# A change to a kernel

A Trainium2 kernel in raw Bass. Each change is traced through the code before it is run; then its result is given, and at the end why.

## The inputs

From the reference program:

~~~python
D_MODEL = 1024
BATCH = 1
SEQ = 256
DEPTH = 2
GRID_W = 64
CTX_LEN = 256
N_MOD = 6
NORM_EPS = 1e-6
NEG_INF = -1e30
ROPE_BASE = 10000.0
Q_BLOCK = 128
A_HEAD_DIM = 64
A_HEADS = D_MODEL // (2 * A_HEAD_DIM)
A_WIDTH = A_HEADS * A_HEAD_DIM
WIN_ROWS_MAX = 8
WIN_COLS = 16
B_WIDTH = D_MODEL // 2
B_CONV = 31
C_WIDTH = D_MODEL // 2
C_CONV = 3
D_QK_DIM = 64
D_V_DIM = 2 * D_QK_DIM
D_HEADS = D_MODEL // (4 * D_QK_DIM)
D_QK_COLS = D_HEADS * 2 * D_QK_DIM
D_WIDTH = D_HEADS * D_V_DIM
EVEN_IN = 3 * A_WIDTH + 2 * B_WIDTH
EVEN_OUT = A_WIDTH + B_WIDTH
ODD_IN = 3 * C_WIDTH + 2 * D_QK_COLS + D_WIDTH
ODD_OUT = C_WIDTH + D_WIDTH
N_GROUPS = 4
EXPERTS_PER_GROUP = 8
N_EXPERTS = N_GROUPS * EXPERTS_PER_GROUP
TOP_K = 2
D_EXPERT = D_MODEL // 4
N_EVEN = (DEPTH + 1) // 2
N_ODD = DEPTH // 2
kernel_name = "hybrid_natten_conformer_shortconv_diffattn_hmoe_dit"
_drawn_inputs = setup_inputs
def setup_inputs(seed: int = 0) -> dict:
    key = jax.random.key(seed)
    ks = iter(jax.random.split(key, 32))
    def nrm(shape, scale):
        return jax.random.normal(next(ks), shape, jnp.float32) * scale
    return {
        "x": nrm((BATCH, SEQ, D_MODEL), 1.0),
        "c": nrm((BATCH, D_MODEL), 1.0),
        "ctx": nrm((BATCH, CTX_LEN, D_MODEL), 1.0),
        "c_ctx": nrm((D_MODEL,), 1.0),
        "w_mod": nrm((DEPTH, D_MODEL, N_MOD * D_MODEL), D_MODEL ** -0.5),
        "b_mod": nrm((DEPTH, N_MOD * D_MODEL), 0.02),
        "norm_mix": 1.0 + nrm((DEPTH, D_MODEL), 0.05),
        "norm_ffn": 1.0 + nrm((DEPTH, D_MODEL), 0.05),
        "norm_final": 1.0 + nrm((D_MODEL,), 0.05),
        "even_w_in": nrm((N_EVEN, D_MODEL, EVEN_IN), D_MODEL ** -0.5),
        "even_w_out": nrm((N_EVEN, EVEN_OUT, D_MODEL), EVEN_OUT ** -0.5),
        "even_rpb": nrm((N_EVEN, A_HEADS, 2 * WIN_ROWS_MAX - 1, 2 * WIN_COLS - 1), 0.02),
        "even_dw": nrm((N_EVEN, B_CONV, B_WIDTH), B_CONV ** -0.5),
        "even_dw_b": nrm((N_EVEN, B_WIDTH), 0.01),
        "even_ln_g": 1.0 + nrm((N_EVEN, B_WIDTH), 0.05),
        "even_ln_b": nrm((N_EVEN, B_WIDTH), 0.01),
        "odd_w_in": nrm((N_ODD, D_MODEL, ODD_IN), D_MODEL ** -0.5),
        "odd_w_out": nrm((N_ODD, ODD_OUT, D_MODEL), ODD_OUT ** -0.5),
        "odd_conv": nrm((N_ODD, C_CONV, C_WIDTH), C_CONV ** -0.5),
        "odd_lambda": nrm((N_ODD, 4, D_QK_DIM), 0.1),
        "odd_subln": 1.0 + nrm((N_ODD, D_V_DIM), 0.05),
        "moe_wg": nrm((DEPTH, D_MODEL, N_GROUPS), D_MODEL ** -0.5),
        "moe_bg": nrm((DEPTH, N_GROUPS), 0.01),
        "moe_we": nrm((DEPTH, D_MODEL, N_EXPERTS), D_MODEL ** -0.5),
        "moe_be": nrm((DEPTH, N_EXPERTS), 0.01),
        "moe_w1": nrm((DEPTH, N_EXPERTS, D_MODEL, D_EXPERT), D_MODEL ** -0.5),
        "moe_w3": nrm((DEPTH, N_EXPERTS, D_MODEL, D_EXPERT), D_MODEL ** -0.5),
        "moe_w2": nrm((DEPTH, N_EXPERTS, D_EXPERT, D_MODEL), D_EXPERT ** -0.5),
    }
def setup_inputs(seed=0):
    import zlib
    import numpy as np
    out = dict(_drawn_inputs(seed))
    spreads = {}
    factors = {'even_rpb': 3.094, 'odd_subln': 2.754}
    for name, (base, spread) in spreads.items():
        noise = np.random.default_rng([zlib.crc32(name.encode()), seed]).standard_normal(out[name].shape)
        drawn = base * np.exp(spread * noise) if base else spread * noise
        out[name] = jnp.asarray(drawn.astype(out[name].dtype))
    for name, factor in factors.items():
        out[name] = (out[name] * factor).astype(out[name].dtype)
    return out
~~~

## The kernel

This version passes the check below. Parts that the changes do not touch are left out, as marked.

~~~python
from contextlib import ExitStack
import numpy as np
import concourse.bass as bass
from concourse import mybir
F32 = mybir.dt.float32
I32 = mybir.dt.int32
F16 = mybir.dt.float16
ALU = mybir.AluOpType
ACT = mybir.ActivationFunctionType
AX = mybir.AxisListType
P = 128
D = 1024
# ... lines 13 to 15 left out
NCH = D // P
GRID_W = 64
# ... lines 18 to 20 left out
A_HEADS = 8
# ... lines 22 to 25 left out
LAM_INIT = 0.8 - 0.6 * float(np.exp(-0.3))
GROUPS = 4
PER_GROUP = 8
EXPERTS = GROUPS * PER_GROUP
BLK = 256
RING = 12
SLOT = NCH * BLK
PER_LOOP = 4
CAP = 64
NBLK = TOK // CAP
SKIP = 2048
MOD_PER_LAYER = 6
BANKS = 8
C_ID, C_SWAP, C_TRI, C_ONE, C_REV, C_IOTA, C_VAL, C_POW, C_OFF = 0, 128, 256, 384, 512, 640, 704, 720, 752
# ... lines 40 to 42 left out
def constants():
# ... lines 44 to 63 left out
    place = np.stack([t // GRID_W, t % GRID_W]).astype(np.float32)
# ... lines 65 to 70 left out
UNITS = 2 * A_HEADS
# ... lines 72 to 77 left out
NORM_ORDER = [(1, 0, 3, 2), (3, 2, 1, 0), (1, 0, 3, 2), (1, 0), (1, 0)]
# ... lines 79 to 81 left out
def psum_plan():
    jobs = []
    def add(name, who, wide=1):
        jobs.append((name, who, wide))
# ... lines 86 to 121 left out
    for i, (what, b, _) in list(enumerate(EVEN_BLOCKS))[2:]:
# ... lines 123 to 129 left out
    for n in range(UNITS):
# ... lines 131 to 139 left out
        if n in COL_AFTER:
            add(("col",) + COL_AFTER[n], "dve")
    add(("OC", 3), "act")
    add(("mean",), "dve")
# ... lines 144 to 149 stand in the diff
    transposed(1, 3, 2)
    norm_and_logits(0, (3, 2))
# ... lines 152 to 159 stand in the diff
    def conv_halves(k):
# ... lines 161 to 196 left out
    plan, drained, last_of_bank, at = {}, {"act": 0, "dve": 0}, {}, 0
# ... lines 198 to 207 left out
def slots_before():
    at, n = {}, 0
    even = []
    for i in range(len(EVEN_BLOCKS)):
        even.append((("in0", i), 1))
# ... lines 213 to 235 stand in the diff
    plan = psum_plan()
    at = slots_before()
    ctx = ExitStack()
    with ctx:
        def sb(name, shape, dt=F32):
            return ctx.enter_context(nc.sbuf_tensor(name, shape, dt))
        def sem(name):
            return ctx.enter_context(nc.semaphore(name))
        X = sb("X", [P, 4, D])
        ring = sb("ring", [P, RING, SLOT])
        RH = sb("RH", [P, 4096])
# ... lines 247 to 254 stand in the diff
        craw = sb("craw", [P, 2, NCH])
# ... lines 256 to 266 stand in the diff
        ps = ctx.enter_context(nc.psum_tensor("ps", [P, BANKS, 512], F32))
        ident = const[:, C_ID:C_ID + P]
        swap = const[:, C_SWAP:C_SWAP + P]
        reverse = const[:, C_REV:C_REV + P]
        ones = const[:, C_ONE:C_ONE + P]
        iota = const[:, C_IOTA:C_IOTA + CAP]
# ... lines 273 to 285 left out
        GF = modrow[:, 0:4, :].rearrange("p v n -> p (v n)")
        chan_rows = RAB[:, 0:512]
        V = RAB[:, 0:2048].rearrange("p (t d) -> p t d", t=4)
        Y = RAB[:, 2048:4096].rearrange("p (c t) -> p c t", c=4)
        DP = RAB[:, 2048:4096].rearrange("p (n k) -> p n k", n=4)
        Z = RM[:, :].rearrange("p (c s t) -> p c s t", c=4, s=2)
        SQ = RM[:, 0:2048].rearrange("p (c t) -> p c t", c=4)
        SG = PR
# ... lines 294 to 305 stand in the diff
        XGX, YSX = RH[:, 3072:3584], RH[:, 3584:4096]
        XT = RT[:, 0:1024].rearrange("p (b j a s) -> p b j a s", b=2, j=4, a=2)
        XTX = RT[:, 1024:1536].rearrange("p (j a s) -> p j a s", j=4, a=2)
        SA = RT[0:CAP, 1536:2048].rearrange("p (b f) -> p b f", b=2)
        HID = RT[0:CAP, 2048:2560].rearrange("p (b f) -> p b f", b=2)
# ... lines 311 to 325 left out
        lam = small[:, 116:124]
        subln = small[:, 124:125]
        sublns = small[:, 125:126]
# ... lines 329 to 331 left out
        topw = small[:, 152:160].rearrange("p (t k) -> p t k", t=4)
# ... lines 333 to 336 left out
        def temp(at, *shape):
            n = int(np.prod(shape))
            names = "abcd"[:len(shape)]
            return RM[:, at:at + n].rearrange(f"p ({' '.join(names)}) -> p {' '.join(names)}",
                                              **{k: v for k, v in zip(names, shape)})
        logits = temp(0, 4, GROUPS + EXPERTS)
        chosen = RM[:, 144:208].bitcast(F16).rearrange("p (t e) -> p t e", t=4)
        first_choice, second_choice = temp(272, 4, EXPERTS), temp(400, 4, EXPERTS)
        masked, cand = temp(528, 4, EXPERTS), temp(656, 4, EXPERTS)
        choices, ranked = temp(272, 2, 4, EXPERTS), temp(528, 2, 4, EXPERTS)
        gcand, ghot = temp(912, 4, GROUPS), temp(928, 4, GROUPS)
        rarg = temp(960, 5, 4)
# ... lines 349 to 355 stand in the diff
        rows_of = PR[:, 1, 0:256].bitcast(F16).rearrange("p (n v e) -> p n v e", n=8, v=2)
        psum_full = sem("psum_full")
        act_drained = sem("act_drained")
# ... lines 359 to 365 stand in the diff
            sem(n) for n in ("ld_const", "ld_x", "ld_ctx", "ld_c", "ld_bmod", "ld_rows", "ld_grow",
                             "ld_lam", "ld_rot", "ld_final"))
# ... lines 368 to 374 left out
        x_normed = sem("x_normed")
# ... lines 376 to 381 left out
        ld_bias1 = {v: sem(f"ld_bias1_{v}") for v in range(MOD_PER_LAYER)}
        bias_ready = sem("bias_ready")
        max_ready = sem("max_ready")
# ... lines 385 to 390 left out
        h_stored = sem("h_stored")
        router_exp = sem("router_exp")
        router_max = sem("router_max")
# ... lines 394 to 400 stand in the diff
        xT_full, xT_ready = sem("xT_full"), sem("xT_ready")
# ... lines 402 to 414 left out
        lam_sums, lam_exp, lam_ready = sem("lam_sums"), sem("lam_exp"), sem("lam_ready")
# ... lines 416 to 428 left out
        h_before = [sum(norm_tiles[:k]) for k in range(6)]
        xu_mix = [8, 8 + 4 + 4]
        xu_moe = [8 + 4, 8 + 4 + 4 + 2]
        def hT_drained(eng, k):
            last = NORM_ORDER[k][-1]
            drained(eng, "hT", k, last, 0)
            drained(eng, "hT", k, last, 1)
# ... lines 436 to 439 left out
        def full(eng, *name):
            eng.wait_ge(psum_full, plan[name]["full"])
            return bank_of(name)
# ... lines 443 to 448 stand in the diff
            word = eng.value_load(extra_i[0:1, l, i:i + 1] if isinstance(i, int) else
                                  extra_i[0:1, l, bass.ds(i, 1)], min_val=0, max_val=4095)
            return [(word >> (3 * q)) & 7 for q in range(PER_LOOP)]
        def load_gate(eng, l, v):
            streams = (LATENT, CONTEXT)[:2 - l]
            eng.wait_ge(gate_stored[l, v], 16 * len(streams))
            for s in streams:
                eng.dma_start(G[:, s, :], gate_row[l, v][s:s + 1, :].broadcast_to([P, D])).then_inc(ld_gate[l, v], 16)
        def bias_row(eng, v):
            bias = A["b_mod"][1].rearrange("(v j n) -> v j n", j=4, n=BLK)
            for s in (LATENT, CONTEXT):
                eng.dma_start(modrow[s:P:32, v, :], bias[v]).then_inc(ld_bias1[v], 16)
                if v in (1, 4):
                    name = "norm_mix" if v == 1 else "norm_ffn"
                    eng.dma_start(grow[s:P:32, v // 4, :],
                                  A[name][1].rearrange("(j n) -> j n", n=BLK)).then_inc(ld_bias1[v], 16)
        def store_gate(eng, l, v):
            for s in (LATENT, CONTEXT)[:2 - l]:
                eng.dma_start(gate_row[l, v][s, :].rearrange("(j n) -> j n", n=BLK),
                              modrow[s:P:32, v, :]).then_inc(gate_stored[l, v], 16)
        def position_bias(eng, h):
            rpb = A["even_rpb"]
            rows, cols = rpb.shape[2:]
            for half, row in ((0, 5), (1, 4)):
                src = bass.AP(rpb.tensor, (h * rows + row) * cols + WIN_COLS - GRID_W,
                              [[1, GRID_W], [cols, 6], [1, GRID_W]])
                eng.dma_start(BIAS[64 * half:64 * half + 64, h % 4, :, :], src).then_inc(
                    ld_bias[h % 4], 16)
        def router_weights(eng, l):
            for a in (0, 1):
                half = slice(512 * a, 512 * (a + 1))
                eng.dma_start(WR[:, 4 * a:4 * a + 4, 0:GROUPS],
                              A["moe_wg"][l, half, :].rearrange("(c p) n -> p c n", p=P)).then_inc(ld_router[l], 16)
# ... lines 482 to 487 left out
        def chained(eng, semaphore):
            count = [0]
            def step(ins, wait=True):
                count[0] += 1
                ins.then_inc(semaphore, 1)
                if wait:
                    eng.wait_ge(semaphore, count[0])
# ... lines 495 to 498 left out
        def _(sp):
            sp.dma_start(const[:, :], A["consts"]).then_inc(ld_const, 16)
            slots_filled = [0]
            def load(halves):
                n = slots_filled[0]
                if n >= RING:
                    sp.wait_ge(ring_free, n - RING + 1)
                for dst, src in halves(ring[:, n % RING, :]):
                    sp.dma_start(dst, src).then_inc(landed[n % RING], 16)
# ... lines 508 to 526 left out
            def experts(l):
                base = at[f"moe{l}"]
                assert slots_filled[0] == base
                def weight(slot, landing, i, q, k):
                    e = i * PER_LOOP + q
                    one = slice(e, e + 1) if isinstance(e, int) else bass.ds(e, 1)
                    w = A[("moe_w1", "moe_w3", "moe_w2")[k]][l, one, :, :]
                    for a in (0, 1):
                        if k < 2:
                            src = w[:, 512 * a:512 * (a + 1), :].rearrange("e (p j) n -> p (e j n)", j=4)
                        else:
# ... lines 538 to 582 stand in the diff
            modulation(0, (1,))
            for i, (_, _, b) in enumerate(EVEN_BLOCKS):
                columns(A["even_w_in"][0], b, rows="tiles")
                if i == 0:
                    modulation(0, (0,))
                if i == 5:
                    drained(sp, "col", 0, 0)
                    bias_row(sp, 0)
                    bias_row(sp, 1)
# ... lines 592 to 594 left out
                    modulation(MOD_BEHIND[i][0], MOD_BEHIND[i][1:])
# ... lines 596 to 601 stand in the diff
            modulation(1, (0,))
            sp.wait_ge(max_ready, 2)
            for h in (4, 5):
                position_bias(sp, h)
            sp.wait_ge(gate_stored[0, 2], 32)
            bias_row(sp, 2)
            modulation(1, (1,))
            drained(sp, "col", 0, 3)
            bias_row(sp, 3)
            modulation(1, (3,))
            sp.wait_ge(max_ready, 6)
            for h in (6, 7):
                position_bias(sp, h)
            drained(sp, "col", 0, 4)
            bias_row(sp, 4)
            drained(sp, "mod", 0, 5)
# ... lines 618 to 630 stand in the diff
                    modulation(1, (5,))
# ... lines 632 to 641 left out
        def _(pe):
# ... lines 643 to 652 left out
            def free(k):
                free_due[0] += k
# ... lines 655 to 658 left out
            def slot(n):
                pe.wait_ge(landed[n % RING], 32 * (n // RING + 1))
# ... lines 661 to 679 left out
            def columns_of(l, v):
                bank = open_bank("col", l, v)
                if v in (1, 4):
                    pe.wait_ge(row_scale, 2 * l + (1 if v == 1 else 2))
                else:
                    drained(pe, "mod", l, v)
                pick = ident.rearrange("p (j k) -> p j k", j=4)[:, :, 0:2]
                for hf in (0, 1):
                    mm = pe.matmul(bank[:, 8 * hf:8 * hf + 8].rearrange("p (j s) -> p j s", j=4),
                                   modrow[:, v, P * hf:P * (hf + 1)], pick, start=True, stop=True)
                    freed(mm)
                close(mm)
# ... lines 692 to 769 left out
            def ranks(l):
                T = tiles_of[l]
                bank = open_bank("rank", l)
                pe.wait_ge(one_hot, l + 1)
                M, tri, every = chosen, zero_one[:, 0, :], zero_one[:, 1, :]
# ... lines 775 to 784 left out
            def slot_rows(l, part):
                T = tiles_of[l]
                n_blocks = T * P // CAP
# ... lines 788 to 801 left out
            def experts(l):
                n0, base = EXPERTS * l, at[f"moe{l}"]
# ... lines 804 to 806 left out
                def T(i, q, start=False):
                    n, b = i * PER_LOOP + (n0 + q), q % 2
                    pe.wait_ge(gathered[q % 4], (i + ((n0 + q) // 4 + 1)) * 16)
                    if not start:
                        pe.wait_ge(xT_ready, n - 1)
                    for j in range(4):
                        mm = pe.transpose(ps[:, b, P * j:P * (j + 1)], XG[:, q % 4, j:512:4], ident)
                        if j == 0:
# ... lines 815 to 826 stand in the diff
                def U(i, q, start=False):
# ... lines 828 to 862 left out
                def more(i, q, count):
                    w = [weight(i, q, k, wait=False) for k in (0, 1)]
                    bank = ps[:, 7, :]
                    with pe.If(count > 0):
                        with pe.Fori(0, count):
# ... lines 868 to 878 left out
                            for f in (0, 1):
                                mm = pe.transpose(bank[:, CAP * f:CAP * (f + 1)], HIDX[:, f:BLK:2],
                                                  ident[0:CAP, 0:CAP])
                            mm.then_inc(x_hidT_full, 1)
# ... lines 883 to 890 stand in the diff
                    Hd(i, q - 1)
                    U(i, q)
                    more(i, q, count)
                    used(i, q, (0, 1))
                    Dn(i, q - 1)
                    used(i, q - 1, (2,))
# ... lines 897 to 904 left out
                pe.wait_ge(extra_ready, l + 1)
                c = extra_counts(pe, l, 0)
                more(0, 0, c[0])
# ... lines 908 to 914 stand in the diff
                c = extra_counts(pe, l, LAST_GROUP)
                for q in range(PER_LOOP):
                    step(LAST_GROUP, q, c[q], ahead=(q < PER_LOOP - 1))
                Hd(LAST_GROUP, PER_LOOP - 1)
                Dn(LAST_GROUP, PER_LOOP - 1)
                used(LAST_GROUP, PER_LOOP - 1, (2,))
                pe.wait_ge(y_ready, n0 + EXPERTS)
# ... lines 922 to 1043 left out
                mm = pe.matmul(bank, ones, Y[:, ct, :], start=(ct == 0), stop=(ct == 3))
            close(mm)
# ... lines 1046 to 1051 stand in the diff
                mm = pe.matmul(bank, ones, SQ[:, ct, :], start=(ct == 0), stop=(ct == 3))
            close(mm)
# ... lines 1054 to 1116 left out
            def projected(what, b):
                w = slot(in1[what, b])
                tok = SEQ if what == "dq" else TOK
                for ft in (0, 1):
                    bank = open_bank(what, b, ft)
                    first = b == 0 and ft == 0
# ... lines 1123 to 1132 left out
            def conv_halves(n):
                for what, b, ft in CONV_WITH[n]:
                    w = slot(in1[what, b])
                    bank = open_bank(what, b, ft)
# ... lines 1137 to 1144 stand in the diff
            stream_T(CONTEXT)
# ... lines 1146 to 1200 left out
        def _(act):
# ... lines 1202 to 1220 left out
            def norm_tile(k, i):
                T = norm_tiles[k]
# ... lines 1223 to 1231 left out
            def squares_of(l, t, h):
                T, part = tiles_of[l], sumsq_parts[:, l, t, :]
                place = NORM_ORDER[1 + 2 * l].index(t)
# ... lines 1235 to 1489 left out
            for b in (0, 1):
                for f in (0, 1):
                    bank = full(act, "dv", b, f)
                    drain(V[:, 2 * f:2 * f + 2, BLK * b:BLK * (b + 1)], bank.rearrange("p (t n) -> p t n", t=2))
# ... lines 1494 to 1511 left out
            for g in (0, 1):
                drain(dT[:, 2 * g:2 * g + 2, :], full(act, "DT", g).rearrange("p (h q) -> p h q", h=2), ACT.Identity, scale=sublns)
            for h in (0, 1):
                squares_of(1, 1, h)
# ... lines 1516 to 1522 stand in the diff
            for i, t in enumerate(TILE_ORDER[2]):
                act.wait_ge(final_ready, i + 1)
                act.dma_start(A["out"][0, P * t:P * (t + 1), :], H[:, t, :]).then_inc(stored, 16)
        @block.vector
        def _(dve):
# ... lines 1528 to 1533 left out
            step(dve.tensor_copy(zero_one[:, 0, :], const[:, C_TRI:C_TRI + P]), wait=False)
            step(dve.tensor_copy(zero_one[:, 1, :], ones))
            def modulation(l, v):
# ... lines 1537 to 1542 left out
                if v in (1, 4):
                    drained(dve, "mod", l, v)
                    dve.scalar_tensor_tensor(out=modrow[:, v, :], in0=modrow[:, v, :], scalar=1.0,
                                             in1=grow[:, v // 4, :], op0=ALU.add, op1=ALU.mult).then_inc(row_scale, 1)
            def normed_tile(k, t):
                dve.wait_ge(norm_root, h_before[k] + NORM_ORDER[k].index(t) + 1)
                step(dve.reciprocal(rstd[:, k, t:t + 1], root[:, k, t:t + 1]))
                dve.tensor_scalar(H[:, t, :], X[:, t, :], rstd[:, k, t:t + 1], None, ALU.mult).then_inc(x_normed, 1)
            def final_tile(t):
                dve.wait_ge(norm_root, h_before[4] + NORM_ORDER[4].index(t) + 1)
                step(dve.reciprocal(rstd[:, 4, t:t + 1], root[:, 4, t:t + 1]))
                dve.wait_ge(ld_final, 16)
# ... lines 1555 to 1599 left out
            def first_of(best, hot, ts):
                n = ts.stop - ts.start
                c, every = cand[:, ts, :], [P, n, EXPERTS]
# ... lines 1603 to 1630 left out
            def route(l):
                T = tiles_of[l]
# ... lines 1633 to 1636 left out
                dve.tensor_tensor(rarg[:, 4, 0:T], emax2[:, 0:T], emax[:, 0:T], ALU.subtract).then_inc(router_max, 1)
                for k in (0, 1):
                    step(dve.tensor_tensor(rows_of[:, k * T:(k + 1) * T, :, :],
                                           choices[:, k, 0:T, :].unsqueeze(2).broadcast_to([P, T, 2, EXPERTS]),
                                           const[:, C_VAL + 8 * k:C_VAL + 8 * k + 2 * T].rearrange("p (t v) -> p t v", v=2)
                                           .unsqueeze(3).broadcast_to([P, T, 2, EXPERTS]), ALU.mult), wait=False)
                bank = full(dve, "rank", l)
                step(dve.tensor_tensor(ranked[:, :, 0:T, :], choices[:, :, 0:T, :],
                                       bank[:, 0:EXPERTS * T].rearrange("p (t e) -> p t e", t=T).unsqueeze(1)
                                       .broadcast_to([P, 2, T, EXPERTS]), ALU.mult), wait=False)
# ... lines 1647 to 1649 left out
                n_blocks = T * P // CAP
# ... lines 1651 to 1660 left out
                done(dve.tensor_scalar(idx[:, 0, :, :].rearrange("p v e -> p (v e)"), bank[:, 0:2 * EXPERTS],
                                       const[:, C_OFF:C_OFF + 1], None, ALU.add))
                for b in range(2, n_blocks):
# ... lines 1664 to 1688 stand in the diff
                n0 = EXPERTS * l
                def hidden(i, q):
                    n, b = i * PER_LOOP + (n0 + q), q % 2
                    dve.wait_ge(gate_ready, n + 1)
                    dve.tensor_tensor(HID[:, b, :], SA[:, b, :], ps[CAP:P, 2 + b, 0:BLK], ALU.mult).then_inc(hid_ready, 1)
# ... lines 1694 to 1698 left out
                def more(q, count):
                    bank = ps[:, 7, :]
                    with dve.If(count > 0):
                        with dve.Fori(0, count):
# ... lines 1703 to 1705 left out
                            dve.tensor_tensor(HIDX, SAX, bank[CAP:P, 0:BLK], ALU.mult).then_inc(x_hid_ready, 1)
# ... lines 1707 to 1713 left out
                dve.wait_ge(extra_ready, l + 1)
# ... lines 1715 to 1745 left out
            def columns_of(l, v):
                done(dve.tensor_copy(cols[:, 2 * l + v // 3, v % 3, :, :, :].rearrange("p h j s -> p (h j s)"),
                                     full(dve, "col", l, v)[:, 0:16]))
# ... lines 1749 to 1791 left out
            def maxima(n):
                ft, qt = n // 4, n % 4
                bank = full(dve, "S", n)
                if n >= 1:
                    dve.wait_ge(max_ready, n)
# ... lines 1797 to 1802 left out
                dve.tensor_scalar(nmax[:, 2 * n:2 * n + 2], small[:, 96:98], -1.0, None, ALU.mult).then_inc(max_ready, 1)
            def normalise(n):
# ... lines 1805 to 1809 left out
                step(dve.tensor_scalar(probs[:, 0, :], probs[:, 0, :], rsum[:, 0:1], None, ALU.mult), wait=False)
# ... lines 1811 to 1814 left out
            for n in range(UNITS):
# ... lines 1816 to 1821 left out
                if n in COL_AFTER:
                    columns_of(*COL_AFTER[n])
            bank = full(dve, "mean")
            for ct in range(4):
                ins = dve.scalar_tensor_tensor(out=Y[:, ct, :], in0=bank, scalar=-1.0 / 512, in1=Y[:, ct, :],
# ... lines 1827 to 1835 stand in the diff
                dve.tensor_tensor(Y[:, ct, :], Y[:, ct, :], SD, ALU.mult).then_inc(ln_scaled, 1)
            dve.wait_ge(ln_scaled, 4)
# ... lines 1838 to 1849 stand in the diff
                gated_half(0, 1, h)
            modulated(0, 3)
            modulated(0, 2)
            normed_tile(1, 1)
# ... lines 1854 to 1861 stand in the diff
            stream_T(LATENT)
# ... lines 1863 to 1870 left out
            dve.wait_ge(ld_rot, 16)
            stream_T(CONTEXT)
            def diff_maxima(n):
                banks = [full(dve, "DS", n, m) for m in (0, 1)]
                for m in (0, 1):
                    step(dve.tensor_reduce((m1, m2)[m], banks[m], AX.X, ALU.max), wait=False)
                step.sync()
                dve.tensor_scalar(nmax[:, 2 * n:2 * n + 2], small[:, 96:98], -1.0, None, ALU.mult).then_inc(max_ready, 1)
                dve.wait_ge(max_ready, UNITS + n + 1)
            def diff_normalise(n):
                drained(dve, "DS", n, 1)
                if n >= 1:
                    dve.wait_ge(probs_ready, UNITS + n)
                k, first, second = 2 * (n % 4), DP[:, 2 * (n % 2), :], DP[:, 2 * (n % 2) + 1, :]
                step(dve.reciprocal(rsum[:, 0:2], sums[:, k:k + 2]))
                step(dve.tensor_tensor(rsum[:, 2:3], rsum[:, 1:2], lam[:, 5:6], ALU.mult), wait=False)
# ... lines 1887 to 1953 left out
        def _(pool):
# ... lines 1955 to 1975 left out
            def experts(l):
# ... lines 1977 to 1983 left out
                def gather(i, q):
                    n = i * PER_LOOP + (n0 + q)
                    pool.wait_ge(xT_full, n - 3)
                    e = i * PER_LOOP + q
                    col = idx[:, 0, 0, e:e + 1] if isinstance(e, int) else idx[:, 0, 0, bass.ds(e, 1)]
                    pool.tensor_copy(GIDX[q % 4], col).then_inc(gidx_ready, 1)
                    pool.wait_ge(gidx_ready, n + 1 - PER_LOOP * (l + 1))
                    pool.sem_inc(pool_passed, 1)
                    pool.indirect_dma_start(out=XG[:, q % 4, :], out_offset=None, in_=hrow[l],
                                            in_offset=bass.IndirectOffsetOnAxis(ap=GIDX[q % 4], axis=0),
                                            bounds_check=2 * tokens[l] - 1, oob_is_err=False).then_inc(gathered[q % 4], 16)
                def scatter(i, q):
# ... lines 1996 to 1998 left out
                    col = idx[:, 0, 1, e:e + 1] if isinstance(e, int) else idx[:, 0, 1, bass.ds(e, 1)]
# ... lines 2000 to 2035 left out
                def ahead(i, q, count):
                    with pool.If(count > 0):
                        fetch(i * PER_LOOP + q, 0)
                def more(i, q, count):
                    with pool.If(count > 0):
                        with pool.If(count > 1):
                            with pool.Fori(0, count - 1) as k:
                                finish()
# ... lines 2044 to 2056 stand in the diff
                    first_gather(q)
                pool.wait_ge(extra_ready, l + 1)
                counts = extra_counts(pool, l, 0)
                ahead(0, 0, counts[0])
# ... lines 2061 to 2070 left out
                for b in (0, 1):
                    pool.wait_ge(scattered[b], 16 * (n0 + EXPERTS) // 2)
# ... lines 2073 to 2089 left out
def kernel(**inputs):
# ... lines 2091 to 2093 left out
    consts, rotary = constants()
# ... lines 2095 to 2103 left out
~~~

## The check

Each version is built for the chip and then run in the instruction-level simulator with its race detector on. The run must end, and the outputs must be finite and agree with the reference within bounds. A version can fail by a data race, a semaphore race, a deadlock, NaN or inf, wrong values, a read of memory that it has not written, or a refusal by the build. The simulator fills memory that was never written with NaN and refuses most reads of bytes that still belong to an earlier tile.

## Change 1, to the kernel above

~~~diff
--- before.py
+++ after.py
@@ -144,6 +144,8 @@
     add(("mod", 1, 2), "dve")
     add(("col", 1, 1), "dve")
     add(("col", 1, 0), "dve")
+    add(("col", 1, 4), "dve")
+    add(("col", 1, 3), "dve")
     add(("var",), "act")
     for t in (3, 2, 1):
         mixed(0, t)
@@ -152,8 +154,6 @@
     add(("rank", 0), "dve")
     add(("slots", 0, 0), "dve")
     add(("slots", 0, 1), "dve")
-    add(("col", 1, 4), "dve")
-    add(("col", 1, 3), "dve")
     def stream(s):
         for i in range(4):
             add(("xT", s, i), "act" if i % 2 else "dve")
@@ -213,23 +213,27 @@
         if i in MOD_BEHIND:
             even.append((("mod",) + MOD_BEHIND[i], 4))
     for name, slots in (("mod01", 4), even[0], ("mod00", 4), *even[1:], ("mod", 4 * len(MOD_ORDER)), ("mod12", 4),
-                        ("out0", 4), ("moe0", MOE_SLOTS), ("in1", 6), ("mod15", 4), ("conv1", 6), ("out1", 4),
-                        ("moe1", MOE_SLOTS)):
+                        ("out0", 4), ("moe0", MOE_SLOTS[0]), ("in1", 6), ("mod15", 4), ("conv1", 6), ("out1", 4),
+                        ("moe1", MOE_SLOTS[1])):
         at[name] = n
         n += slots
     return at
-SPARE = {(3, 0): 0, (3, 1): 1, (2, 2): 2}
-HELD = [(1, 2), (3, 0), (3, 1)]
-MOE_SLOTS = 3 * EXPERTS - len(SPARE)
-FIRST = {(0, 0): 0, (0, 1): 1, (1, 0): 2, (1, 1): 3, (0, 2): 4, (2, 0): 5, (2, 1): 6, (1, 2): 7, (3, 2): 10}
+SPARE = {0: {(1, 2): 3, (2, 2): 0, (4, 2): 4, (5, 2): 1, (7, 2): 2, (8, 2): 5},
+         1: {(1, 2): 6, (3, 2): 4, (4, 2): 0, (6, 2): 1, (7, 2): 3, (9, 2): 2, (11, 0): 5}}
+MOE_SLOTS = [3 * EXPERTS - len(SPARE[l]) for l in (0, 1)]
 LAST_GROUP = EXPERTS // PER_LOOP - 1
-def ring_place(base, i, q, k):
-    if isinstance(i, int) and i == 0 and (q, k) in FIRST:
-        return base + FIRST[q, k]
-    if k < 2:
-        return base + 3 * q - 4 + k
-    final = isinstance(i, int) and (i, q) == (LAST_GROUP, PER_LOOP - 1)
-    return base + 3 * q + 1 - (2 if final else 0)
+PEELED = 3
+def order_of_use():
+    for e in range(EXPERTS):
+        yield from ((e, 0), (e, 1))
+        if e:
+            yield e - 1, 2
+    yield EXPERTS - 1, 2
+IN_RING = {l: [w for w in order_of_use() if w not in SPARE[l]] for l in (0, 1)}
+def ring_place(l, i, q, k):
+    if isinstance(i, int):
+        return IN_RING[l].index((PER_LOOP * i + q, k))
+    return IN_RING[l].index((PER_LOOP * PEELED + q, k)) - RING * PEELED
 ODD_BLOCKS = [("dq", 0, 6), ("dq", 1, 7), ("dk", 0, 8), ("dk", 1, 9), ("dv", 0, 10), ("dv", 1, 11),
               ("cc", 0, 2), ("cu", 0, 4), ("cb", 0, 0), ("cc", 1, 3), ("cu", 1, 5), ("cb", 1, 1)]
 def trunk(nc, A):
@@ -247,8 +251,8 @@
         RT = sb("RT", [P, 4096])
         RAB = sb("RAB", [P, 4096])
         G = sb("G", [P, 2, D])
-        modrow = sb("modrow", [P, MOD_PER_LAYER, BLK])
-        grow = sb("grow", [P, 2, BLK])
+        mod_rows = sb("mod_rows", [P, MOD_PER_LAYER + 2, BLK])
+        modrow, grow = mod_rows[:, 0:MOD_PER_LAYER, :], mod_rows[:, MOD_PER_LAYER:, :]
         const = sb("const", [P, C_END])
         csilu = sb("csilu", [P, NCH, 32])
         zero_one = sb("zero_one", [P, 2, P], F16)
@@ -256,11 +260,11 @@
         WR = sb("WR", [P, NCH, 64])
         RB = sb("RB", [P, GROUPS + EXPERTS])
         RM = sb("RM", [P, 2288])
-        BIAS = sb("BIAS", [P, 4, 6, 64])
+        BIASF = sb("BIAS", [P, SLOT])
         PR = sb("PR", [P, 2, 512])
         chan = sb("chan", [P, 4, 40])
         cols = sb("cols", [P, 4, 2, 2, 4, 2])
-        small = sb("small", [P, 256])
+        small = sb("small", [P, 216])
         idx = sb("idx", [P, NBLK, 2, EXPERTS], I32)
         sidx = sb("sidx_all", [P, 24], I32)
         extra_i = sb("extra_i", [1, 2, EXPERTS // PER_LOOP], I32)
@@ -294,12 +298,14 @@
         SD = PR[:, 0, :]
         CU = RM[:, 0:4 * (SEQ + 2)].rearrange("p (c t) -> p c t", c=4)
         CC = RM[:, 1032:1032 + 1024].rearrange("p (c t) -> p c t", c=4)
-        BIASF = BIAS[:, :, :, :].rearrange("p h j k -> p (h j k)")
-        LAMROW, LAM_JUNK = BIASF[:, 512:768], BIASF[:, 768:896].rearrange("p (i n) -> p i n", i=2)
+        BIAS = BIASF[:, 0:1536].rearrange("p (h j k) -> p h j k", h=4, j=6)
+        LAMROW, LAM_JUNK = BIASF[:, 1536:1792], BIASF[:, 1792:1920].rearrange("p (i n) -> p i n", i=2)
         COS, SIN = BIASF[:, 0:SEQ], BIASF[:, SEQ:2 * SEQ]
         CV = BIASF[:, 512:1536].rearrange("p (c t) -> p c t", c=4)
         OD = PR[:, :, :].rearrange("p a b -> p (a b)").rearrange("p (n d) -> p n d", n=8)
-        spare = [RAB[:, 0:2048], RAB[:, 2048:4096], G[:, :, :].rearrange("p s d -> p (s d)")]
+        spare = [RAB[:, 0:2048], RAB[:, 2048:4096], G[:, :, :].rearrange("p s d -> p (s d)"), BIASF[:, :],
+                 mod_rows[:, :, :].rearrange("p v n -> p (v n)"), RM[:, 0:SLOT],
+                 X[:, 2:4, :].rearrange("p t d -> p (t d)")]
         back = [RT[:, 0:2048], RT[:, 2048:4096], RAB[:, 0:2048], RAB[:, 2048:4096]]
         XG = RH[:, 0:2048].rearrange("p (b d) -> p b d", b=4)
         YS = RH[:, 2048:3072].rearrange("p (b d) -> p b d", b=2)
@@ -349,7 +355,7 @@
         rexp = temp(980, 5, 4)
         gmax, emax, emax2, least, gsum = [temp(1000 + 4 * i, 4) for i in range(5)]
         rank_of = temp(1020, 8)
-        count, blocks, packed = temp(1032, EXPERTS), temp(1064, EXPERTS), temp(1096, EXPERTS)
+        count = temp(1032, EXPERTS)
         words = temp(1128, EXPERTS // PER_LOOP)
         at_slot = RM[:, 1136:1648].bitcast(F16).rearrange("p (b n s) -> p b n s", b=2, n=8)
         LT = RM[:, 1648:2160].rearrange("p (t n) -> p t n", t=4)
@@ -359,7 +365,7 @@
         dve_drained = sem("dve_drained")
         landed = [sem(f"landed{i}") for i in range(RING)]
         ring_free = sem("ring_free")
-        spare_landed = [sem(f"spare_landed{k}") for k in range(3)]
+        spare_landed = [sem(f"spare_landed{k}") for k in range(len(spare))]
         gate_stored = {(l, v): sem(f"gate_stored{l}{v}") for l in (0, 1) for v in (2, 5)}
         ld_gate = {(l, v): sem(f"ld_gate{l}{v}") for l in (0, 1) for v in (2, 5)}
         ld_const, ld_x, ld_ctx, ld_c, ld_bmod, ld_rows, ld_grow, ld_lam, ld_rot, ld_final = (
@@ -394,7 +400,7 @@
         one_hot = sem("one_hot")
         slot_hot = sem("slot_hot")
         slot_used = sem("slot_used")
-        extra_ready = sem("extra_ready")
+        extra_ready, routed = sem("extra_ready"), sem("routed")
         gidx_ready, sidx_ready = sem("gidx_ready"), sem("sidx_ready")
         gathered = [sem(f"gathered{i}") for i in range(4)]
         scattered = [sem(f"scattered{i}") for i in range(2)]
@@ -443,6 +449,8 @@
         def drained(eng, *name):
             job = plan[name]
             eng.wait_ge(act_drained if job["who"] == "act" else dve_drained, job["drained"])
+        def spare_filled(l, n):
+            return 32 * sum(n in SPARE[m].values() for m in range(l + 1))
         def job_after(i, q, k):
             return (i, q + k) if q + k < PER_LOOP else (i + 1, q + k - PER_LOOP)
         def extra_counts(eng, l, i):
@@ -538,45 +546,73 @@
                             src = w.rearrange("e (p f) n -> p f (e n)", p=P)[:, a, :]
                         sp.dma_start(slot[:, 1024 * a:1024 * (a + 1)], src).then_inc(landing, 16)
                 def in_ring(i, q, k):
-                    s = ring_place(base, i, q, k)
+                    s = base + ring_place(l, i, q, k)
                     sp.wait_ge(ring_free, i * RING + (s - RING + 1))
                     weight(ring[:, s % RING, :], landed[s % RING], i, q, k)
-                def in_spare(k):
-                    q = 2 if k == 2 else 3
-                    weight(spare[k], spare_landed[k], 0, q, k)
-                for q, k in ((0, 0), (0, 1), (1, 0), (1, 1)):
-                    in_ring(0, q, k)
+                def next_in_ring(n):
+                    for _ in range(n):
+                        e, k = next(ahead)
+                        in_ring(e // PER_LOOP, e % PER_LOOP, k)
+                def in_spare(n):
+                    (e, k), = [w for w, place in SPARE[l].items() if place == n]
+                    weight(spare[n], spare_landed[n], e // PER_LOOP, e % PER_LOOP, k)
+                ahead = iter(IN_RING[l])
                 if l == 0:
+                    next_in_ring(4)
+                    sp.wait_ge(lam_sums, 1)
+                    in_spare(3)
                     drained(sp, "OC", 3)
                     in_spare(0)
-                for q, k in ((0, 2), (2, 0), (2, 1), (1, 2)):
-                    in_ring(0, q, k)
-                if l == 0:
+                    next_in_ring(4)
+                    drained(sp, "col", 1, 3)
+                    sp.wait_ge(gate_stored[1, 2], 16)
+                    in_spare(4)
+                    next_in_ring(2)
                     full(sp, "out", 0, 0, 1)
+                    in_spare(1)
+                    drained(sp, "out", 0, 0, 1)
+                    in_spare(2)
                 else:
+                    next_in_ring(2)
+                    sp.wait_ge(x_normed, h_before[3])
+                    in_spare(6)
+                    next_in_ring(4)
+                    sp.wait_ge(gate_stored[1, 5], 16)
+                    in_spare(4)
+                    next_in_ring(2)
                     full(sp, "DO", 2 * D_HEADS - 1)
                     in_spare(0)
-                in_spare(1)
-                drained(sp, "out", l, 0, 1)
-                in_spare(2)
-                in_ring(1, 0, 0)
-                sp.wait_ge(gathered[1], 16 * (EXPERTS // PER_LOOP * l + 1))
-                in_ring(1, 0, 1)
-                in_ring(0, 3, 2)
-                in_ring(1, 1, 0)
-                in_ring(1, 1, 1)
-                in_ring(1, 0, 2)
-                for q in (2, 3):
-                    in_ring(1, q, 0)
-                    in_ring(1, q, 1)
-                    in_ring(1, q - 1, 2)
-                with sp.Fori(2, LAST_GROUP + 1) as i:
+                    in_spare(1)
+                    full(sp, "DT", 1)
+                    in_spare(3)
+                    next_in_ring(2)
+                    drained(sp, "out", 1, 0, 1)
+                    in_spare(2)
+                    next_in_ring(1)
+                if l == 0:
+                    sp.wait_ge(gathered[1], 16)
+                    next_in_ring(2)
+                else:
+                    sp.wait_ge(h_stored, 16 * 6)
+                    next_in_ring(1)
+                    sp.wait_ge(gathered[1], 16 * (EXPERTS // PER_LOOP + 1))
+                sp.wait_ge(routed, l + 1)
+                in_spare(5)
+                for e, k in ahead:
+                    if e < PER_LOOP * PEELED and (e, k) != (PER_LOOP * PEELED - 1, 2):
+                        in_ring(e // PER_LOOP, e % PER_LOOP, k)
+                with sp.Fori(PEELED, LAST_GROUP + 1) as i:
                     for q in range(PER_LOOP):
                         in_ring(i, q, 0)
                         in_ring(i, q, 1)
                         in_ring(i, q - 1, 2)
                 in_ring(LAST_GROUP, PER_LOOP - 1, 2)
-                slots_filled[0] += MOE_SLOTS
+                slots_filled[0] += MOE_SLOTS[l]
+                if l == 0:
+                    bias_row(sp, 5)
+                    sp.dma_start(BIASF[:, 0:512], A["rotary"]).then_inc(ld_rot, 16)
+                else:
+                    sp.dma_start(GF, A["norm_final"].rearrange("(o d) -> o d", o=1).broadcast_to([P, D])).then_inc(ld_final, 16)
                 load_gate(sp, l, 5)
             sp.dma_start(X[:, 0:2, :], A["x"][0].rearrange("(t p) d -> p t d", p=P)).then_inc(ld_x, 16)
             sp.dma_start(X[:, 2:4, :], A["ctx"][0].rearrange("(t p) d -> p t d", p=P)).then_inc(ld_ctx, 16)
@@ -596,6 +632,7 @@
             modulation(0, (4,))
             router_weights(sp, 0)
             sp.dma_start(subln, A["odd_subln"].rearrange("o p -> p o")).then_inc(ld_lam, 16)
+            sp.dma_start(LAMROW, A["odd_lambda"].rearrange("o a b -> o (a b)").broadcast_to([P, 256])).then_inc(ld_lam, 16)
             drained(sp, "mod", 0, 2)
             store_gate(sp, 0, 2)
             modulation(0, (5,))
@@ -618,13 +655,8 @@
             store_gate(sp, 0, 5)
             modulation(1, (4,))
             modulation(1, (2,))
-            sp.wait_ge(gate_stored[0, 5], 32)
-            bias_row(sp, 5)
             for b in range(4):
                 columns(A["even_w_out"][0], b, rows="tiles")
-            sp.wait_ge(max_ready, UNITS)
-            sp.dma_start(LAMROW, A["odd_lambda"].rearrange("o a b -> o (a b)").broadcast_to([P, 256])).then_inc(ld_lam, 16)
-            sp.dma_start(BIASF[:, 0:512], A["rotary"]).then_inc(ld_rot, 16)
             experts(0)
             for i, (_, _, b) in enumerate(ODD_BLOCKS):
                 if i == 6:
@@ -815,12 +847,12 @@
                             freed(mm)
                     mm.then_inc(xT_full, 1)
                 def weight(i, q, k, wait=True):
-                    if isinstance(i, int) and i == 0 and (q, k) in SPARE:
-                        n = SPARE[q, k]
+                    if isinstance(i, int) and (PER_LOOP * i + q, k) in SPARE[l]:
+                        n = SPARE[l][PER_LOOP * i + q, k]
                         if wait:
-                            pe.wait_ge(spare_landed[n], 32 * (l + 1))
+                            pe.wait_ge(spare_landed[n], spare_filled(l, n))
                         return spare[n]
-                    s = ring_place(base, i, q, k)
+                    s = base + ring_place(l, i, q, k)
                     if wait:
                         pe.wait_ge(landed[s % RING], (i + (s // RING + 1)) * 32)
                     return ring[:, s % RING, :]
@@ -883,8 +915,7 @@
                             pe.wait_ge(x_hidT_ready, x)
                             down(weight(i, q, 2), lambda f: HTX[:, f, :], bank).then_inc(x_y_full, 1)
                 def used(i, q, ks):
-                    first = isinstance(i, int) and i == 0
-                    free(sum(not (first and (q, k) in HELD) for k in ks))
+                    free(sum(not isinstance(i, int) or (PER_LOOP * i + q, k) not in SPARE[l] for k in ks))
                 def step(i, q, count, ahead=True):
                     if ahead:
                         T(*job_after(i, q, 1))
@@ -908,7 +939,11 @@
                 used(0, 0, (0, 1))
                 for q in range(1, PER_LOOP):
                     step(0, q, c[q])
-                with pe.Fori(1, LAST_GROUP) as i:
+                for i in range(1, PEELED):
+                    c = extra_counts(pe, l, i)
+                    for q in range(PER_LOOP):
+                        step(i, q, c[q])
+                with pe.Fori(PEELED, LAST_GROUP) as i:
                     c = extra_counts(pe, l, i)
                     for q in range(PER_LOOP):
                         step(i, q, c[q])
@@ -1046,6 +1081,8 @@
             modulation(1, 2, at["mod12"])
             columns_of(1, 1)
             columns_of(1, 0)
+            columns_of(1, 4)
+            columns_of(1, 3)
             bank = open_bank("var")
             for ct in range(4):
                 pe.wait_ge(squared, ct + 1)
@@ -1137,8 +1174,6 @@
                     close(by_feature(bank[:, 0:SEQ], w, ft, hT[:, :, 0:SEQ]))
                     if ft == 1:
                         free(1)
-            columns_of(1, 4)
-            columns_of(1, 3)
             stream_T(LATENT)
             for b in (0, 1):
                 projected("dq", b)
@@ -1516,7 +1551,6 @@
             norm_and_logits(1, ())
             router_exps(1)
             table(ACT.Silu)
-            act.dma_start(GF, A["norm_final"].rearrange("(o d) -> o d", o=1).broadcast_to([P, D])).then_inc(ld_final, 16)
             experts(1)
             outputs_back(1)
             combine_pair(1, 0)
@@ -1664,25 +1698,27 @@
                     if b >= 3:
                         dve.wait_ge(slot_used, (0, NBLK - 2)[l] + b - 2)
                     hot(b)
-                dve.wait_ge(router_exp, l + 1)
-                step(dve.tensor_reduce(gsum[:, 0:T], rexp[:, 0:T, :], AX.X, ALU.add))
-                step(dve.scalar_tensor_tensor(out=gsum[:, 0:T], in0=rexp[:, 4, 0:T], scalar=1.0, in1=gsum[:, 0:T],
-                                              op0=ALU.add, op1=ALU.mult))
-                step(dve.reciprocal(topw[:, 0:T, 0], gsum[:, 0:T]))
-                step(dve.tensor_tensor(topw[:, 0:T, 1], rexp[:, 4, 0:T], topw[:, 0:T, 0], ALU.mult))
+                over = temp(528, EXPERTS, n_blocks - 1)[0:1, :, :]
+                every = [1, EXPERTS, n_blocks - 1]
                 drained(dve, "rank", l)
-                step(dve.tensor_scalar(blocks[0:1, :], count[0:1, :], float(CAP), None, ALU.is_gt))
-                for b in range(2, n_blocks):
-                    step(dve.scalar_tensor_tensor(out=blocks[0:1, :], in0=count[0:1, :], scalar=float(CAP * b),
-                                                  in1=blocks[0:1, :], op0=ALU.is_gt, op1=ALU.add))
-                step(dve.tensor_tensor(packed[0:1, :], blocks[0:1, :], const[0:1, C_POW:C_POW + EXPERTS], ALU.mult))
-                step(dve.tensor_reduce(words[0:1, :], packed[0:1, :].rearrange("p (w e) -> p w e", e=PER_LOOP), AX.X, ALU.add))
+                step(dve.scalar_tensor_tensor(out=over, in0=count[0:1, :].unsqueeze(2).broadcast_to(every), scalar=1.0 / CAP,
+                                              in1=iota[0:1, 1:n_blocks].unsqueeze(1).broadcast_to(every),
+                                              op0=ALU.mult, op1=ALU.is_gt))
+                step(dve.tensor_tensor(over, over, const[0:1, C_POW:C_POW + EXPERTS].unsqueeze(2).broadcast_to(every), ALU.mult))
+                step(dve.tensor_reduce(words[0:1, :], over.rearrange("p (w q) b -> p w (q b)", q=PER_LOOP), AX.X, ALU.add))
                 bank = full(dve, "slots", l, 1)
                 done(dve.tensor_scalar(idx[:, 1:n_blocks, :, :].rearrange("p b v e -> p (b v e)"),
                                        bank[:, 0:2 * EXPERTS * (n_blocks - 1)],
                                        const[:, C_OFF:C_OFF + 1], None, ALU.add))
                 drained(dve, "slots", l, 1)
                 dve.tensor_copy(extra_i[0:1, l, :], words[0:1, :]).then_inc(extra_ready, 1)
+                dve.wait_ge(router_exp, l + 1)
+                step(dve.tensor_reduce(gsum[:, 0:T], rexp[:, 0:T, :], AX.X, ALU.add))
+                step(dve.scalar_tensor_tensor(out=gsum[:, 0:T], in0=rexp[:, 4, 0:T], scalar=1.0, in1=gsum[:, 0:T],
+                                              op0=ALU.add, op1=ALU.mult))
+                step(dve.reciprocal(topw[:, 0:T, 0], gsum[:, 0:T]))
+                dve.wait_ge(extra_ready, l + 1)
+                dve.tensor_tensor(topw[:, 0:T, 1], rexp[:, 4, 0:T], topw[:, 0:T, 0], ALU.mult).then_inc(routed, 1)
             extras = dve.alloc_register("dve_extras")
             dve.reg_mov(extras, 0)
             def experts(l):
@@ -1827,9 +1863,17 @@
                                                op0=ALU.mult, op1=ALU.add)
                 ins.then_inc(centred, 1)
             done(dve.tensor_copy(m1, bank[:, 0:1]))
+            dve.wait_ge(ld_lam, 32)
+            for i in (0, 1):
+                step(dve.tensor_tensor_reduce(LAM_JUNK[:, i, :], LAMROW[:, 128 * i:128 * i + 64],
+                                              LAMROW[:, 128 * i + 64:128 * i + 128], 1.0, 0.0, ALU.mult, ALU.add,
+                                              lam[:, i:i + 1]), wait=False)
+            dve.tensor_scalar(sublns, subln, 1.0 - LAM_INIT, None, ALU.mult).then_inc(lam_sums, 1)
             modulation(1, 2)
             columns_of(1, 1)
             columns_of(1, 0)
+            columns_of(1, 4)
+            columns_of(1, 3)
             drained(dve, "var")
             step(dve.reciprocal(SD, SD))
             for ct in range(4):
@@ -1838,12 +1882,6 @@
             for t in (3, 2):
                 for h in (0, 1):
                     gated_half(0, t, h)
-            dve.wait_ge(ld_lam, 32)
-            for i in (0, 1):
-                step(dve.tensor_tensor_reduce(LAM_JUNK[:, i, :], LAMROW[:, 128 * i:128 * i + 64],
-                                              LAMROW[:, 128 * i + 64:128 * i + 128], 1.0, 0.0, ALU.mult, ALU.add,
-                                              lam[:, i:i + 1]), wait=False)
-            dve.tensor_scalar(sublns, subln, 1.0 - LAM_INIT, None, ALU.mult).then_inc(lam_sums, 1)
             for t in (3, 2):
                 normed_tile(1, t)
             for h in (0, 1):
@@ -1854,8 +1892,6 @@
             norm_and_logits(0, (3, 2))
             route(0)
             experts(0)
-            columns_of(1, 4)
-            columns_of(1, 3)
             combine_pair(0, 0)
             for t in (1, 0):
                 normed_tile(2, t)
@@ -2044,13 +2080,13 @@
                                 fetch(i * PER_LOOP + q, k + 1)
                         finish()
                 def one(i, q, counts, last=False, first=False):
-                    if not last:
-                        gather(i + 1, q)
                     more(i, q, counts[q])
                     if q + 1 < PER_LOOP:
                         ahead(i, q + 1, counts[q + 1])
                     elif not last:
                         ahead(i + 1, 0, extra_counts(pool, l, i + 1)[0])
+                    if not last:
+                        gather(i + 1, q)
                     if not first:
                         scatter(i, q - 1)
                 for q in range(PER_LOOP):
~~~

### Trace

1. Hunks in order.
- `psum_plan`: jobs ("col",1,4) and ("col",1,3) move ahead of ("var",). PE's and DVE's `columns_of` calls move with them.
- `slots_before`, `SPARE`, `MOE_SLOTS`, `IN_RING`, `ring_place`: a new table says which weights go to spare places. `PEELED = 3`, and `HELD` and `FIRST` are removed.
- `mod_rows` merges modrow and grow (8×256 = 2048 floats). BIASF becomes 2048 wide, LAMROW moves to 1536, and `small` shrinks to 216.
- `spare` grows to seven places. New semaphore `routed`, new `spare_filled`.
- SP `experts`: new load order, peeled groups, loop from 3. `bias_row(5)`, the rotary load and GF are reissued at the end. The old waits on `gate_stored[0,5]` and `max_ready` UNITS are removed.
- PE: `weight`, `used`, two more peeled groups.
- ACT: the GF load is removed.
- DVE `route`: the block count becomes one tensor op and `topw` moves to the end. The lambda sums move earlier.
- Pool: the gather in `one` moves after `more` and `ahead`.

2. PSUM order. PE now opens col 1 1, 1 0, 1 4, 1 3, then var. The plan has the same order, and DVE copies in that order before `drained(dve, "var")`. The producer of modrow 3 and 4, `modulation(1, (4,))`, is issued by SP before the even output weights. Much of PE's and DVE's modulation text is left out here, so only the printed order is confirmed, and it agrees.

3. Space. BIASF goes from 1536 to 2048 floats, +2048 bytes. `small` goes from 256 to 216, -160 bytes. `mod_rows` equals the old two buffers. Net growth is under 2 KiB; the total cannot be formed from the printed lines.

4. Slot counts. Layer 0 has 96 - 6 = 90 ring weights and layer 1 has 96 - 7 = 89. These match `slots_filled[0] += MOE_SLOTS[l]`, so the assert on `base` holds. The peeled list plus the loop must also total 90. Groups 3 to 7 give 5×12 loads, of which the first is preceded by (11,2) inside the loop, and one final load follows. 61 loads in all leaves 29 before the loop. Experts 0 to 11 have 36 weights, minus 6 spare, minus (11,2), which is 29. The counts agree.

5. `ring_place` for a register `i`. For (12,0) in layer 0, 29 entries precede it, so its index is 29. The function returns 29 - 36 = -7. SP waits for `i * RING + (s - RING + 1)`, which at i = 3 is 36 + base - 7 - 11 = base + 18 = (base + 29) - 11. That is the right value. PE's landed count `(i + (s // RING + 1)) * 32` is right too, since adding 36 adds three trips.

6. `ring_place` for an int `i`. Does it return the same relative number? The removed code gave `base + 3 * q - 4 + k` for k < 2, relative to `i`, for every int group above 0. The new branch is `return IN_RING[l].index((PER_LOOP * i + q, k))`, an absolute index. The callers are unchanged: SP still adds `i * RING`, and PE still adds `i`. For i = 0 both terms vanish.

7. First trip with i = 1, layer 0. The in-ring order is (0,0) 0, (0,1) 1, (1,0) 2, (1,1) 3, (0,2) 4, (2,0) 5, (2,1) 6, (3,0) 7, (3,1) 8, (4,0) 9. The two `next_in_ring(4)` calls place 0 to 7. `next_in_ring(2)` places 8 and then calls `in_ring(1, 0, 0)` with s = base + 9. Its wait is ring_free ≥ 12 + base + 9 - 11 = base + 10. The correct threshold would be base - 2.

8. Can ring_free reach base + 10? Exactly base slots were filled before, by the assert. Only base + 9 are filled at this wait, numbers 0 to 8 of the layer. PE frees a slot only in `used`, after using it: (0,0) and (0,1), (1,0) and (1,1), (0,2), (2,0) and (2,1), then (3,0) and (3,1). `used` skips (1,2) and (2,2), which are in SPARE. That is nine, so the most it can reach is base + 9. The next free would be (4,0), which SP has not loaded.

9. PE's side. `step(1, 0, ...)` calls `U(1, 0)`, which asks `weight(1, 0, 0)`. Its landed threshold is `(1 + (s // RING + 1)) * 32`, one fill more than the one it wants, and even the right fill has not been issued. PE waits on SP and SP on PE. `pe.Fori` is never reached. The final `in_ring(LAST_GROUP, 3, 2)` has the same excess, 7×12 = 84.

10. Is (4,0) perhaps reached through another path? `e, k = next(ahead)` and `in_ring(e // PER_LOOP, ...)` give Python ints, 4 // 4 = 1. No other branch applies. The deadlock holds on every schedule.

11. Spare 3, BIASF. SP waits for `lam_sums` ≥ 1. DVE gives that after the mean, after all 16 units and after both lambda reductions. ScalarE/VectorE queues are strict FIFO (the PSUM page of the Trainium skill), so the bias reads by DVE lie before it. LAMROW at 1536:1792 does not meet the bias tiles in 0:1536.

12. Spare 4, all of mod_rows. SP waits for `drained(sp, "col", 1, 3)` and `gate_stored[1, 2]` ≥ 16. `store_gate(sp, 0, 5)` also reads modrow[:, 5], and the removed line `sp.wait_ge(gate_stored[0, 5], 32)` was its wait. The next printed wait on that semaphore is in `load_gate(sp, 0, 5)`, at the end of `experts`. The DMA page of the Trainium skill says that nothing orders DMAs across the 16 engines. No wait on that semaphore stands between that read and the spare load. In practice the store precedes it by several weight loads and many waits.

13. `over` is temp(528, 32, n_blocks-1). With TOK/CAP = 8 blocks that is 224 floats, up to 752, clear of count at 1032. It overlaps `masked`, `cand` and `ranked`; the left-out route lines decide their last reads. Count/64 > b is exact. Summing the products with C_POW over q and b gives the same packed words.

14. `routed` follows the last `topw` op, which reads `rexp` and `gsum`, so spare 5 over RM is guarded for those reads. SP never gets there in layer 0. The Pool reorder keeps `gather(i+1, q)` four ahead; T needs `gathered` only one job later.

15. Weighing. The fault of steps 6 to 9 is arithmetic and certain: SP waits for base + 10 while at most base + 9 can be freed. A race on the read of modrow 5 is only a doubt, and is less sure to be met. The forecast is that the run stops with SP at the ring_free wait for expert 4 of layer 0 and PE at its landed wait.

Verdict before the run: it deadlocks (chance of passing: 3 in 100).

### Result

The version deadlocked.

~~~text
DeadlockException: Deadlock detected!
simulate(): machine quiescent with 7 timeline(s) still parked — deadlock:
  Core 0: PE waits for SP, SP waits for PE.
  The program has branches, so an instruction said to be still to come may never run.
  Core 0: PE is stuck at I-2785 (EventSemaphore, just before kernel.py:869): landed7 (Sem110) is 160 and must be >= 224. SP I-305 (DMACopy, kernel.py:547) would add 16, but SP is stuck at it; 15 more instructions would add to it.
  Core 0: SP is stuck at I-305 (DMACopy, kernel.py:547): ring_free (Sem115) is 67 and must be >= 68. PE I-2857 (Matmult, kernel.py:890) would add 2, but comes 55 instructions after I-2785, where PE is stuck; 76 more instructions would add to it.
  Core 0: ACT is stuck at I-7476 (Activation, kernel.py:1353): up_full (Sem194) is 4 and must be >= 5. PE I-2801 (Matmult, kernel.py:869) would add 1, but comes 16 instructions after I-2785, where PE is stuck; 35 more instructions would add to it.
  Core 0: PL is stuck at I-13819 (FusedRegOps, just before kernel.py:2036): y_ready (Sem200) is 3 and must be >= 4. ACT I-7507 (Activation, kernel.py:1358) would add 1, but comes 13 instructions after I-7476, where ACT is stuck; 20 more instructions would add to it.
  Core 0: DVE is stuck at I-9332 (TensorTensor, kernel.py:1729): gate_ready (Sem195) is 4 and must be >= 5. ACT I-7476 (Activation, kernel.py:1353) would add 1, but ACT is stuck at it; 19 more instructions would add to it.
~~~

## Trying a fix

Step 6 names the fault and steps 7 to 9 its effect: with base 58, slot 67 makes SP want `ring_free` 68 while 67 is reached, and PE want `landed7` 224 while it is 160. Subtracting `RING * i` serves both callers; step 12's dropped store wait also returns.

~~~diff
--- before.py
+++ after.py
@@ -233,5 +233,5 @@
 def ring_place(l, i, q, k):
     if isinstance(i, int):
-        return IN_RING[l].index((PER_LOOP * i + q, k))
+        return IN_RING[l].index((PER_LOOP * i + q, k)) - RING * i
     return IN_RING[l].index((PER_LOOP * PEELED + q, k)) - RING * PEELED
 ODD_BLOCKS = [("dq", 0, 6), ("dq", 1, 7), ("dk", 0, 8), ("dk", 1, 9), ("dv", 0, 10), ("dv", 1, 11),
@@ -567,4 +567,5 @@
                     drained(sp, "col", 1, 3)
                     sp.wait_ge(gate_stored[1, 2], 16)
+                    sp.wait_ge(gate_stored[0, 5], 32)
                     in_spare(4)
                     next_in_ring(2)
~~~

Slot 67 now waits for `ring_free` 56 and `landed7` 192. Negative q gives the same position, and the last load waits for base + 78. The added wait cannot block, since SP issued both stores earlier. The risk is a fault the deadlock hid: reuse of RM, `X` or BIASF as spare places, or the moved Pool gather, where deciding lines are left out. A pass is somewhat more likely than not. Chance of passing: 66 in 100.

The patched version passed the check.

The run confirms the index repair, which covers both layers; the patched version was not run on a chip. "the last load waits for base + 78" holds in layer 0 only: layer 1, with 89 ring weights, has base + 77. The `gate_stored[0, 5]` wait was not tested alone. It gives back the wait that step 12 found missing, at the price that SP may wait there. The patch cures the fault and keeps the change.

## Why change 1 failed

The callers expect a place relative to its group: SP adds `i * RING` to its threshold and PE adds `i` to its count of fills. A place returned as an absolute index therefore counts the group twice. Before the change `base + 3 * q - 4 + k` was relative for each group above 0. The rule is semaphore arithmetic from the code. A chip would hang on the same waits (not run there).

The trace in hindsight. The forecast was right, by the true cause; steps 6 to 9 decided it.

Step 2 is false in "The producer of modrow 3 and 4, `modulation(1, (4,))`": row 3 comes from `modulation(1, (3,))`. Step 14 is false in "the last `topw` op, which reads `rexp` and `gsum`": it reads `rexp` and `topw[:, 0:T, 0]`. Step 4 is false in "the first is preceded by (11,2)": the loop loads (12,0) and (12,1) first and (11,2) third; its counts stand.

Step 12's doubt about modrow 5 was not settled by the patched version's run. The failing version had issued the load into spare 4 before it stopped, and its result names no race there. The patched version adds the wait, so its pass does not show whether the load was safe without it. Step 12's "In practice" remark speaks of distance in the program, which alone gives no order between the two DMAs. Steps 2 and 13 rest partly on left-out lines.

To carry over. When a loop over a ring is partly unrolled, put the first unrolled trip after trip 0 through the index function and through every caller that adds its own trip offset, and compare the wait value with the most frees possible by then.
